# A change to a kernel

A Trainium2 kernel in Tile. Each change is traced through the code before it is run; then its result is given, and at the end why.

## The inputs

From the reference program:

~~~python
D_MODEL = 1024
BATCH = 1
SEQ = 2048
DEPTH = 1
CHUNK = 64
GROUP_W = 512
N_GROUPS = 3
D_MIX = N_GROUPS * GROUP_W
H_A = 4
DH_A = GROUP_W // H_A
CONV_K = 4
POOL_WINDOWS = (2, 4, 8, 16)
N_POOL = len(POOL_WINDOWS)
DC_B = GROUP_W // N_POOL
H_C = 4
DH_C = GROUP_W // H_C
N_MEM = 256
EPS = 1e-6
_SIZES = (2 * GROUP_W, GROUP_W, GROUP_W, GROUP_W, 2 * H_A, GROUP_W, GROUP_W, GROUP_W, GROUP_W)
N_IN = sum(_SIZES)
_OFFS = tuple(int(v) for v in np.cumsum(_SIZES)[:-1])
kernel_name = "hybrid_mlstm_pool_memattn_block"
_drawn_inputs = setup_inputs
def setup_inputs(seed: int = 0) -> dict:
    key = jax.random.key(seed)
    ks = jax.random.split(key, 16)
    nrm = jax.random.normal
    f32 = jnp.float32
    x = nrm(ks[0], (BATCH, SEQ, D_MODEL), f32)
    mem = nrm(ks[1], (BATCH, N_MEM, D_MODEL), f32)
    norm_g = 1.0 + 0.1 * nrm(ks[2], (DEPTH, D_MODEL), f32)
    w_in = nrm(ks[3], (DEPTH, D_MODEL, N_IN), f32) * D_MODEL ** -0.5
    b_i = 0.1 * nrm(ks[4], (DEPTH, H_A), f32)
    b_f = jnp.linspace(3.0, 6.0, H_A, dtype=f32)[None, :] + 0.1 * nrm(ks[5], (DEPTH, H_A), f32)
    b_gates = jnp.concatenate([b_i, b_f], axis=-1)
    conv_w = nrm(ks[6], (DEPTH, CONV_K, 2 * GROUP_W), f32) * CONV_K ** -0.5
    conv_b = 0.02 * nrm(ks[7], (DEPTH, 2 * GROUP_W), f32)
    mlstm_norm_g = 1.0 + 0.1 * nrm(ks[8], (DEPTH, GROUP_W), f32)
    pool_w = nrm(ks[9], (DEPTH, N_POOL, DC_B, DC_B), f32) * DC_B ** -0.5
    pool_scale = 1.0 + 0.1 * nrm(ks[10], (DEPTH, GROUP_W), f32)
    mem_norm_g = 1.0 + 0.1 * nrm(ks[11], (DEPTH, D_MODEL), f32)
    w_mem_kv = nrm(ks[12], (DEPTH, D_MODEL, 2 * GROUP_W), f32) * D_MODEL ** -0.5
    w_out = nrm(ks[13], (DEPTH, D_MIX, D_MODEL), f32) * D_MIX ** -0.5
    final_norm_g = 1.0 + 0.1 * nrm(ks[14], (D_MODEL,), f32)
    return {"x": x, "mem": mem, "norm_g": norm_g, "w_in": w_in, "b_gates": b_gates,
            "conv_w": conv_w, "conv_b": conv_b, "mlstm_norm_g": mlstm_norm_g,
            "pool_w": pool_w, "pool_scale": pool_scale, "mem_norm_g": mem_norm_g,
            "w_mem_kv": w_mem_kv, "w_out": w_out, "final_norm_g": final_norm_g}
def setup_inputs(seed=0):
    import zlib
    import numpy as np
    out = dict(_drawn_inputs(seed))
    spreads = {}
    factors = {'conv_b': 24.902, 'mem_norm_g': 8.0, 'mlstm_norm_g': 4.166, 'pool_scale': 4.37}
    for name, (base, spread) in spreads.items():
        noise = np.random.default_rng([zlib.crc32(name.encode()), seed]).standard_normal(out[name].shape)
        drawn = base * np.exp(spread * noise) if base else spread * noise
        out[name] = __import__('jax').numpy.asarray(drawn.astype(out[name].dtype))
    for name, factor in factors.items():
        out[name] = (out[name] * factor).astype(out[name].dtype)
    return out
~~~

## The kernel

This version passes the check below. Parts that the changes do not touch are left out, as marked.

~~~python
import math
from contextlib import ExitStack
import numpy as np
import concourse.bacc as bacc
import concourse.bass as bass
import concourse.tile as tile
from concourse import mybir
from concourse.bass_utils import run_bass_kernel_spmd
from concourse.masks import make_identity
F32 = mybir.dt.float32
F32R = mybir.dt.float32r
AF = mybir.ActivationFunctionType
ALU = mybir.AluOpType
AX = mybir.AxisListType
P = 128
SEQ = 2048
D = 1024
KD = D // P
NB = 4
BW = SEQ // NB
NT = SEQ // P
H = 4
GW = 512
NMEM = 256
MT = NMEM // P
KO = 3 * GW // P
WINS = (2, 4, 8, 16)
EPS = 1e-6
BIG = 1e30
SC = 1.0 / math.sqrt(P)
HL = 15
C_NG, C_MG, C_CW, C_CB, C_OG, C_RAT, NCOL = 0, 8, 16, 48, 56, 64, 128
FORMS = ("A11", "S2", "A12", "S1", "S3", "S4", "A22")
CH_ORDER = (("A11", "B11", "P", True), ("S2", "T2", "U", True), ("A12", "B21", "P", False),
# ... lines 35 to 41 stand in the diff
    dma_out = nc.scalar.dma_start
    NC_ = NT * H
    def r32(t):
        return t.bitcast(F32)
    now = [0]
    due = []
    def later(n, fn):
        due.append((now[0] + n, fn))
# ... lines 50 to 55 left out
    def flush():
        while due:
            tick()
    def pool(name, bufs=1, side="left"):
        cm = tc.tile_pool(name=name, bufs=bufs, side=side, reuse_waits="tile")
# ... lines 61 to 63 left out
    with ExitStack() as outer:
        cp = outer.enter_context(tc.tile_pool(name="cp", bufs=1))
        dp = outer.enter_context(tc.tile_pool(name="dp", bufs=1, space=bass.MemoryType.DRAM))
        ps = outer.enter_context(tc.tile_pool(name="ps", bufs=2, space=bass.MemoryType.PSUM))
        def const(shape, name, dtype=F32):
            return cp.tile(shape, dtype, name=name, tag=name)
        def bank(shape, tag):
            return ps.tile(list(shape), F32, name=tag, tag=tag, bufs={"mm": 4}.get(tag, 2))
        col = const([P, NCOL], "col")
        ident = const([P, P], "ident")
        ones = const([P, P], "ones")
        mask = const([P, P], "mask")
        mhalf = const([P, 16], "mhalf")
        bgb = const([P, 8], "bgb")
# ... lines 78 to 84 stand in the diff
        halo = const([P, 8, 4], "halo")
        uhalo = const([P, 4, 16], "uhalo")
        e16 = const([P, 8], "e16")
        wgp = const([P, KD * 16 + 112], "wgp", F32R)
        wgn = const([P, 4 * 16 + 112], "wgn", F32R)
        d_qk = [dp.tile([P, 4, 8, P], F32, name=f"d_qk{b}", tag=f"d_qk{b}") for b in range(NB)]
        d_y = [dp.tile([P, 4, 8, P], F32, name=f"d_y{b}", tag=f"d_y{b}") for b in range(NB)]
        d_tok = [dp.tile([4, P, 3 * GW], F32, name=f"d_t{b}", tag=f"d_t{b}") for b in range(NB)]
        d_a = dp.tile([NC_, P], F32, name="d_a", tag="d_a")
        d_e = dp.tile([NC_, P], F32, name="d_e", tag="d_e")
        d_km = dp.tile([P, 2, H, NMEM], F32, name="d_km", tag="d_km")
        d_vm = dp.tile([P, 2, MT, GW], F32, name="d_vm", tag="d_vm")
        V.memset(ones, 1.0)
# ... lines 98 to 103 left out
        xcm, xp = pool("xp", side="right")
        wcm, wb = pool("wb")
        ecm, ep = pool("ep")
        pools = {}
        def misc(shape, name, dtype=F32, tag=None, bufs=None):
            return pools["m"].tile(shape, dtype, name=name, tag=tag or name, bufs=bufs)
        def ev(name, dtype=F32, shape=(P, BW), tag=None):
            tag = tag or (name if name in ("s1", "u2") else "e")
            return ep.tile(list(shape), dtype, name=name, tag=tag, bufs=1 if tag == "e" else 2)
        def small(shape, name):
            return pools["m"].tile(shape, F32, name=name, tag="s" + "_".join(map(str, shape)), bufs=4)
        def xslot(i, shape, name, dtype=F32):
            return xp.tile(shape, dtype, name=name, tag=f"x{i}")
        def mm3(po, ah, al, bh, bl, first, last, pin=False):
            ins = T.matmul(po, ah, bh, start=first, stop=False, skip_group_check=True)
            if pin:
                tc.keep_in_program_order(ins)
            T.matmul(po, ah, bl, start=False, stop=False, skip_group_check=True)
            T.matmul(po, al, bh, start=False, stop=last, skip_group_check=True)
        def rsqrt_mean(dst, src, w, n):
            ms = small([P, 16], "ms")
            V.tensor_scalar(ms[:, :w], src, 1.0 / n, EPS, ALU.mult, ALU.add)
            G.tensor_tensor(dst, ms[:, :w], mhalf[:, :w], ALU.pow)
        def bcast(src_cols, w):
            dg = ev("dg", shape=(P, 4, P))
# ... lines 129 to 135 stand in the diff
        def make_y(s):
            return [[[misc([P, BW], f"y{i}{h}{k}") for k in range(4)] for h in range(2)] for i in range(2)]
        def load_y_raw(s, y, i, h):
            b = 2 * s + i
            for k in range(4):
                dma(y[i][h][k], xT[4 * h + k, :, b * BW:(b + 1) * BW])
        def scale_y(s, y, i, halves=(0, 1)):
            b = 2 * s + i
            if 0 in halves:
                rbs[b] = bcast(rt[:, 4 * b:4 * b + 4], 4)
            rb = rbs[b]
            for h in halves:
                for k in range(4):
                    g = col[:, C_NG + 4 * h + k:C_NG + 4 * h + k + 1]
                    V.scalar_tensor_tensor(y[i][h][k], y[i][h][k], g, rb, ALU.mult, ALU.mult)
        def x_split(f, srcs):
            fi = FORMS.index(f)
            xf[f] = []
            for k in range(4):
                t = xp.tile([P, 2, BW], F32R, name=f"x{f}_{k}", tag=f"x{4 * fi + k}")
                A.activation(t[:, 0], srcs[k], AF.Copy)
                V.tensor_tensor(t[:, 1], srcs[k], r32(t[:, 0]), ALU.subtract)
                xf[f].append(t)
        def x_steps(y):
            (a, b_), (c, d) = y
            e = [misc([P, BW], f"ye{k}") for k in range(4)]
# ... lines 162 to 164 left out
            return {
                "A11": lambda: x_split("A11", a),
                "A12": lambda: x_split("A12", b_),
                "pre": lambda: each(G, e, c, d, ALU.add),
                "S2": lambda: (each(V, c, a, c, ALU.subtract), each(V, a, e, a, ALU.subtract), x_split("S2", a)),
                "S1": lambda: x_split("S1", e),
                "S3": lambda: x_split("S3", c),
                "S4": lambda: (each(G, b_, b_, a, ALU.subtract), x_split("S4", b_)),
                "A22": lambda: x_split("A22", d),
            }
        NWF, NWR = 8, 4
        cache = {}
        class Quad:
            def __init__(self, kind, s, i):
                self.kind, self.s, self.i = kind, s, i
                self.tok = kind == "tok"
                self.order = TOK_ORDER if self.tok else CH_ORDER
# ... lines 182 to 195 stand in the diff
                    return
                i = self.i
                js = {"qk": (2 * i, 2 * i + 1), "att": (12 + i, 16 + i), "pool": (None, 8 + i)}[self.kind]
                for j, ch in enumerate(js):
                    if ch is None:
                        u = wb.tile([P, D], F32, name="wr", tag="wr", bufs=4)
                        dma(u, wuT[i])
                        pwr = wb.tile([P, P], F32, name="pwr", tag="pwr")
                        dma(pwr, pw[:, i])
                    t = wb.tile([P, KD, P], F32, name="wr", tag="wr", bufs=4)
                    if ch is None:
                        for half in range(2):
                            pw_ = bank([P, 4, P], "aux")
                            for k in range(4):
                                o = (4 * half + k) * P
                                T.matmul(pw_[:, k], u[:, o:o + P], pwr, start=True, stop=True)
                            A.activation(t[:, 4 * half:4 * half + 4], pw_, AF.Copy)
                    else:
                        dma(t, wch[ch])
                    B[f"B1{j + 1}"], B[f"B2{j + 1}"] = t[:, 0:4], t[:, 4:8]
# ... lines 216 to 220 left out
            def slot(self, f):
                tag = "wf" if room["wf"] else "wr"
                room[tag] -= 1
                self.held.setdefault(f, []).append(tag)
                return wb.tile([P, 2, 2, 256] if self.tok else [P, 2, 4, P], F32R, name="wf", tag=tag, bufs={"wf": NWF, "wr": NWR}[tag])
            def prep(self, f):
# ... lines 227 to 234 left out
                B = self.raw
                if f == "T2":
# ... lines 237 to 240 left out
                    B["T2"] = t2
                if f == "T3":
                    V.tensor_tensor(B["B12"], B["B22"], B["B12"], ALU.subtract)
                    B["T3"] = B["B12"]
                if f == "N4":
                    G.tensor_tensor(B["B21"], B["B21"], B["T2"], ALU.subtract)
                    B["N4"] = B["B21"]
                src = B[f]
                out, kept = [], []
                for kk in range(self.cost):
                    t = self.slot(f)
                    part = src[:, 2 * kk:2 * kk + 2] if self.tok else src
                    A.activation(t[:, 0], part, AF.Copy)
                    V.tensor_tensor(t[:, 1], part, r32(t[:, 0]), ALU.subtract)
                    out.append(t)
                    if self.kept:
                        n = f"d_{self.kind}{self.i}{f}{kk}"
                        d = dp.tile([P, D], F32, name=n, tag=n)
                        dma(d, r32(t).rearrange("p a b c -> p (a b c)"))
                        kept.append(d)
                cache[self.kind, self.i, f] = kept
                self.views(f, out)
        quads = []
        for s in range(2):
            rest = [x for i in range(4) for x in (("qk", i), ("pool", 3 - i))] + [("att", i) for i in range(4)]
            seq = [("tok", 0)] + rest + [("tok", 2), ("tok", 1)] if s == 0 else [("tok", 1), ("tok", 0)] + rest + [("tok", 2)]
            quads += [Quad(n, s, i) for n, i in seq]
        stream = [(q, f[1]) for q in quads for f in q.order]
        state = {"next": 0, "loaded": 0, "spare": False}
        room = {"wf": NWF, "wr": 0}
        last_raw = max(i for i, q in enumerate(quads) if not (q.s and q.kept))
        spare_from = stream[7 * last_raw + 7]
        def load_upto(q):
# ... lines 274 to 288 stand in the diff
                if n < len(quads) and f == ("N4" if q.tok else "T3"):
                    load_upto(quads[n])
        def used(q, f):
            for tag in q.held.pop(f):
                room[tag] += 1
            pump()
        def run_ch(q, d11, d12, d21, d22, done):
            banks = {}
            s1 = u2 = v = None
            for n, (xfm, wfm, acc, opens) in enumerate(q.order):
                if opens:
                    banks[acc] = bank([P, BW], "pt" if q.kind != "att" and acc in "UW" else "mm")
                pp = banks[acc]
                for k in range(4):
                    wh, wl = q.forms[wfm][k]
                    mm3(pp, wh, wl, xf[xfm][k][:, 0], xf[xfm][k][:, 1], opens and k == 0, k == 3, pin=q.kind == "att" and k == 0)
                if n == 0:
                    s1 = ev("s1")
                    A.activation(s1, pp, AF.Copy)
                elif n == 1:
                    u2 = ev("u2")
                    V.tensor_tensor(u2, pp, s1, ALU.add)
                elif n == 2:
                    if d11 is not None:
                        A.activation(d11, pp, AF.Copy)
                    done(0, pp)
                elif n == 3:
                    v = s1
                    V.tensor_tensor(v, pp, u2, ALU.add)
                elif n == 4:
                    V.tensor_tensor(d22, pp, v, ALU.add)
                    done(3, pp)
                elif n == 5:
# ... lines 322 to 328 left out
        def run_tok(q, step=None, pinned=False):
# ... lines 330 to 336 left out
            for n, (xfm, wfm, acc, opens) in enumerate(q.order):
# ... lines 338 to 342 left out
                for bk in range(2):
                    pp = banks[acc][bk]
                    for r in range(2):
                        sl = slice((2 * bk + r) * P, (2 * bk + r + 1) * P)
                        for k in range(4):
                            wh, wl = q.forms[wfm][k]
                            xt = xf[xfm][k]
                            mm3(pp[:, r], xt[:, 0, sl], xt[:, 1, sl], wh, wl, opens and k == 0 and r == 0, k == 3,
                                pin=k == 0 and (opens and r == 1 or pinned and r == 0))
# ... lines 352 to 385 left out
        def gates(s):
            g1, g2 = bank([P, BW], "aux"), bank([P, BW], "aux")
            gs = [ev(f"gs{i}", tag="u2") for i in range(2)]
            def prod(pp, f, wt, k0, first, last):
                for k in range(4):
                    w = wt[:, (k0 + k) * 16:(k0 + k) * 16 + P]
                    T.matmul(pp, w, xf[f][k][:, 0], start=first and k == 0, stop=False, skip_group_check=True)
                    T.matmul(pp, w, xf[f][k][:, 1], start=False, stop=last and k == 3, skip_group_check=True)
# ... lines 394 to 396 left out
            prod(g2, "S3", wgn, 0, True, False)
            prod(g1, "A12", wgp, 4, False, True)
            V.tensor_copy(gs[0][0:16], g1[0:16])
            prod(g2, "A22", wgp, 4, False, True)
            V.tensor_tensor(gs[1][0:16], g2[0:16], ga[0:16], ALU.add)
            def finish_gates():
                for i in range(2):
                    b = 2 * s + i
                    pg = bank([P, 4, 8], "aux")
                    for t in range(4):
                        T.matmul(pg[:, t], gs[i][0:16, t * P:(t + 1) * P], e16[0:16], start=True, stop=True)
                    V.tensor_tensor(gat[:, 4 * b:4 * b + 4], pg, bgb.unsqueeze(1).to_broadcast([P, 4, 8]), ALU.add)
# ... lines 409 to 414 stand in the diff
                t = xslot(24 + i, [P, 2, 2, NMEM], f"mhl{i}", F32R)
                mhl.append(t)
                for q in range(2):
                    k = 2 * i + q
# ... lines 419 to 424 stand in the diff
            A.activation(xr, xr, AF.Square, accum_out=dst)
        def block_rows(b):
            for t in range(4 * b, 4 * b + 4):
                square_rows(xn[t * P:(t + 1) * P], ssq[:, t:t + 1], (4, 5, 16, 17)[t % 4])
        nmw = [0]
        def mem_w(src, shape):
            n = nmw[0] % 2
            nmw[0] += 1
            raw = xslot(18 + n, shape, "mwraw")
            dma(raw, src)
            hi = xslot(20 + 2 * n, shape, "mwh", F32R)
            lo = xslot(21 + 2 * n, shape, "mwl", F32R)
            A.activation(hi, raw, AF.Copy)
            V.tensor_tensor(lo, raw, r32(hi), ALU.subtract)
            return hi, lo
        pkm = []
        def mem_k(h, W):
# ... lines 442 to 448 stand in the diff
            raw = xslot(12 + h % 2, [P, NMEM], "kmt")
            V.tensor_tensor(raw, pp, rmb, ALU.mult)
            hl = xslot(14 + h % 2, [P, 2, NMEM], "kmhl", F32R)
            A.activation(hl[:, 0], raw, AF.Copy)
            V.tensor_tensor(hl[:, 1], raw, r32(hl[:, 0]), ALU.subtract)
            dma_out(d_km[:, :, h], r32(hl))
# ... lines 455 to 469 stand in the diff
                    V.tensor_tensor(hl[:, 1], raw, r32(hl[:, 0]), ALU.subtract)
                    dma_out(d_vm[:, :, i], r32(hl))
        mcm, pools["m"] = pool("m0")
# ... lines 473 to 514 stand in the diff
        dma(bgb, bg.partition_broadcast(P))
        wgr = misc([P, KD, 8], "wgr")
        dma(wgr, wgt)
        wv = wgp[:, 0:KD * 16].rearrange("p (k c) -> p k c", k=KD)
# ... lines 519 to 541 stand in the diff
                t, jj = ts[j], 2 * q.i + j
# ... lines 543 to 549 stand in the diff
                def end():
                    A.activation(c, c, AF.Silu)
                    for i in range(2):
                        dma_out(d_qk[2 * s + i][:, :, jj, :], c[:, i * BW:(i + 1) * BW].rearrange("p (a b) -> p a b", a=4))
                for i in range(3):
                    later(i + 1, lambda i=i: tap(2 - i))
                later(5, end)
            def done(n, pp):
                if n == 1:
                    later(1, lambda: finish_ch(1))
                if n == 2:
                    later(1, lambda: finish_ch(0))
            run_ch(q, ts[0][:, 3:3 + BW], ts[1][:, 3:3 + BW], ts[0][:, 3 + BW:], ts[1][:, 3 + BW:], done)
        def row_norms(t):
            xr = misc([P, D], "xnr")
            dma(xr, xn[t * P:(t + 1) * P])
            A.activation(xr, xr, AF.Square, accum_out=ssq[:, t:t + 1])
        def gate_stats():
# ... lines 568 to 589 left out
            def s1():
                for dst, t in ((igT, igc), (lfT, lf)):
                    pt = bank([NC_, P], "aux")
# ... lines 593 to 597 left out
            def s2():
                pt = bank([1, 2, NC_], "aux")
                T.matmul(pt[:, 0], bT[:, P - 1:P], ident[:NC_, :NC_], start=True, stop=True)
                T.matmul(pt[:, 1], cm[:, P - 1:P], ident[:NC_, :NC_], start=True, stop=True)
                V.tensor_copy(rows[:, 0:2], pt)
# ... lines 603 to 610 left out
            def s3():
                pt = bank([P, NC_], "aux")
                T.matmul(pt, ones[0:1], dc, start=True, stop=True)
                A.activation(decay, pt, AF.Exp)
                pt = bank([NC_, 1], "aux")
                T.matmul(pt, mp_, ones[0:1, 0:1], start=True, stop=True)
                V.tensor_copy(mpc[:NC_], pt)
# ... lines 618 to 624 left out
                dma(d_a, Am)
                dma(d_e, Em)
            def s4():
                pt = bank([P, 3, NC_], "aux")
                for i, t in enumerate((aT, wT, fl)):
                    T.transpose(pt[:, i], t, ident[:NC_, :NC_])
                V.tensor_copy(tcols, pt)
            for i, f in enumerate((s1, s2, s3, s4)):
                later(3 * i + 3, f)
# ... lines 634 to 640 stand in the diff
            V.tensor_tensor(ql, src, r32(qh), ALU.subtract)
            pes, pts, tt = [], [], []
            def scores(half):
                pS = bank([P, 2, NMEM], "aux")
                for i in range(2):
                    sl = slice((2 * half + i) * P, (2 * half + i + 1) * P)
                    mm3(pS[:, i], qh[:, sl], ql[:, sl], kv["kmh"][:, h], kv["kml"][:, h], True, True)
                nm = small([P, 2], "nmx")
                V.tensor_reduce(nm, pS, AX.X, ALU.max)
                V.tensor_scalar(nm, nm, -SC, None, ALU.mult)
                pe = misc([P, 2, NMEM], "pe", bufs=2)
                sm = small([P, 2], "smx")
                for i in range(2):
                    A.activation(pe[:, i], pS[:, i], AF.Exp, scale=SC, bias=nm[:, i:i + 1], accum_out=sm[:, i:i + 1])
                V.reciprocal(sm, sm)
                for i in range(2):
                    V.tensor_scalar(pe[:, i], pe[:, i], sm[:, i:i + 1], None, ALU.mult)
                pes.append(pe)
            def transposes(half):
                if half == 0:
                    pts.extend(bank([P, BW], "pt") for _ in range(MT))
                for m in range(MT):
                    for i in range(2):
                        o = (2 * half + i) * P
                        T.transpose(pts[m][:, o:o + P], pes[half][:, i, m * P:(m + 1) * P], ident)
                if half == 1:
                    for m in range(MT):
                        th = misc([P, BW], "th", F32R, bufs=2)
                        tl = misc([P, BW], "tl", F32R, bufs=2)
                        A.activation(th, pts[m], AF.Copy)
                        V.tensor_tensor(tl, pts[m], r32(th), ALU.subtract)
                        tt.append((th, tl))
            def pv():
                po = bank([P, BW], "aux")
                sl = slice(h * P, (h + 1) * P)
# ... lines 676 to 686 stand in the diff
            q1 = ev("q1")
            def done(n, pp):
                if n == 0:
                    attend(h, 2 * s, pp, zs[0])
                elif n == 1:
                    A.activation(zs[0], zs[0], AF.Silu)
# ... lines 693 to 699 stand in the diff
            win = WINS[g]
            L = 2 * BW
            u = misc([P, HL + L], "uext")
            z = misc([P, L], "zb")
            if s == 0:
                G.memset(u[:, 0:HL], 0.0)
            else:
                G.tensor_copy(u[:, 0:HL], uhalo[:, g, 0:HL])
            def sums():
# ... lines 709 to 711 left out
                def add(step):
                    src = cur[0]
                    t = misc([P, HL + L], "usum", bufs=2)
                    o = HL - (win - 2 * step)
                    V.tensor_tensor(t[:, o:], src[:, o:], src[:, o - step:HL + L - step], ALU.add)
                    cur[0] = t
                def diff():
                    src = cur[0]
                    if s == 0:
                        V.tensor_tensor(src[:, HL:HL + 16], src[:, HL:HL + 16], col[:, C_RAT + 16 * g:C_RAT + 16 * g + 16], ALU.mult)
                    p = src[:, HL:]
                    V.scalar_tensor_tensor(p, p, 1.0 / win, u[:, HL:], ALU.mult, ALU.subtract)
                def end():
                    V.tensor_tensor(z, cur[0][:, HL:], z, ALU.mult)
                    for i in range(2):
                        dma(d_y[2 * s + i][:, :, g, :], z[:, i * BW:(i + 1) * BW].rearrange("p (a b) -> p a b", a=4))
                n = win.bit_length() - 1
                for i in range(n):
                    (add if i == 0 else lambda st: later(i, lambda: add(st)))(1 << i)
                later(n, diff)
                later(n + 1, end)
            def done(n, pp):
                if n == 1:
                    A.activation(z[:, 0:BW], z[:, 0:BW], AF.Silu)
                elif n == 3:
                    A.activation(z[:, BW:], z[:, BW:], AF.Silu)
                elif n == 2:
                    later(1, sums)
            run_ch(q, u[:, HL:HL + BW], z[:, 0:BW], u[:, HL + BW:], z[:, BW:], done)
        def row_norms(t):
            xr = misc([P, D], "xnr")
            dma(xr, xn[t * P:(t + 1) * P])
# ... lines 744 to 755 stand in the diff
                pooling(next(it))
            if not s:
                rsqrt_mean(rt[:, 8:16], ssq[:, 8:16], 8, D)
            flush()
            close(mcm)
        def attention_stage(s, step=None):
# ... lines 762 to 769 stand in the diff
            run_tok(next(it), step, pinned=True)
            flush()
            close(mcm)
        kv = {}
        mixed_stage(0)
        attention_stage(0)
        mcm, pools["m"] = pool("m4")
        y = make_y(1)
        for i in range(2):
            for h in range(2):
                load_y_raw(1, y, i, h)
        xs = x_steps(y)
        old = dict(xf)
        new = {}
        def turn(n):
            if n == 0:
                scale_y(1, y, 0)
                scale_y(1, y, 1)
                xs["pre"]()
            else:
                f = TOK_ORDER[n - 1][0]
                xf.clear()
                xs[f]()
# ... lines 793 to 795 left out
        run_tok(next(it), turn)
        xs["A22"]()
        new["A22"] = xf["A22"]
        xf.update(new)
        run_tok(next(it))
        run_tok(next(it))
        flush()
        close(mcm)
        korder = [8, 7, 9, 6, 10, 5, 11, 4, 0, 1, 2, 3]
        wslots = [8, 10, 4, 6, 12, 14, 16, 18, 20, 22, 24, 26]
        woh, wol = {}, {}
        def prep_wo(i):
# ... lines 808 to 814 stand in the diff
                A.activation(woh[k], raw, AF.Copy)
                V.tensor_tensor(wl, raw, r32(woh[k]), ALU.subtract)
            else:
                g = col[:, C_OG + k:C_OG + k + 1]
                A.activation(woh[k], raw, AF.Copy, scale=g)
                V.scalar_tensor_tensor(wl, raw, g, r32(woh[k]), ALU.mult, ALU.subtract)
        def load_y(c):
            b, cc = divmod(c, 4)
            yr = xp.tile([P, 8, P], F32, name="yr", tag="x0")
            dma(yr, d_y[b][:, cc])
            yh = xp.tile([P, 8, P], F32R, name="ybh", tag=f"x{1 + c % 2}")
            yl = (fp if c % 2 else xp).tile([P, 8, P], F32R, name="ybl", tag="ybl" if c % 2 else "x3")
            A.activation(yh, yr, AF.Copy)
            G.tensor_tensor(yl, yr, r32(yh), ALU.subtract)
            return yh, yl
        def last_step(n):
            if n == 2:
                ybs[0] = load_y(0)
            elif n > 2:
# ... lines 834 to 844 left out
        def out_k(c, i, ys, cols_=(0, 1)):
# ... lines 846 to 862 left out
        def load_chunk(c, dma=nc.sync.dma_start):
            b, cc = divmod(c, 4)
# ... lines 865 to 872 left out
            if c < NV:
                vts.append(sp.tile([P, H, P + 1], F32, name=f"vt{c}", tag=f"vt{c}", bufs=1))
# ... lines 875 to 880 left out
        def cell(c):
# ... lines 882 to 925 left out
            def s_h():
# ... lines 927 to 935 left out
                sq = st([P, P], "sq")
# ... lines 937 to 964 left out
        def finish(c, xr):
# ... lines 966 to 970 left out
            for n in range(2):
                sl = slice(n * 512, (n + 1) * 512)
# ... lines 973 to 978 left out
            if last:
                for n in range(2):
                    sl = slice(n * 512, (n + 1) * 512)
# ... lines 982 to 1024 left out
def _layout(inp):
    f = lambda n: np.asarray(inp[n])
    x, mem = f("x")[0], f("mem")[0]
    win, wkv, wout = f("w_in")[0], f("w_mem_kv")[0], f("w_out")[0]
    cc = np.ascontiguousarray
    def chtile(w, c0):
        return w[:, c0:c0 + P].reshape(KD, P, P).transpose(1, 0, 2).reshape(P, D)
    chs = [j * P for j in range(8)] + [o + j * P for o in (3080, 3592, 4104) for j in range(4)]
    wch = np.stack([chtile(win, c) for c in chs]).reshape(20, P, KD, P)
    def moving(w, nk):
        kk = w.shape[0] // P // nk
        return w.reshape(kk, nk, P, w.shape[1]).transpose(0, 2, 1, 3).reshape(kk, P, nk * w.shape[1])
    wtok = np.stack([win[:, 1024 + 512 * n:1536 + 512 * n].reshape(2, 4, P, 2, 256).transpose(0, 3, 2, 1, 4).reshape(2, 2, P, 1024) for n in range(3)])
    wgt = win[:, 2560:2568].reshape(KD, P, 8).transpose(1, 0, 2)
    wkm = np.stack([chtile(wkv, h * P) for h in range(H)]).reshape(H, P, KD, P)
    wvm = moving(wkv[:, GW:], 2).reshape(4, P, 2, GW)
    tr = lambda v, n: v.reshape(n, P).T
    ratio = np.array([[w / min(t + 1, w) for t in range(16)] for w in WINS], x.dtype).reshape(1, 64)
    cols = np.concatenate([
        tr(f("norm_g")[0], KD), tr(f("mem_norm_g")[0], KD),
        f("conv_w")[0].reshape(4, 8, P).transpose(2, 1, 0).reshape(P, 32), tr(f("conv_b")[0], 8),
        tr(f("mlstm_norm_g")[0], 4), tr(f("pool_scale")[0], 4), np.broadcast_to(ratio, (P, 64))], axis=1)
# ... lines 1047 to 1053 stand in the diff
    }
def kernel(**inputs):
    arrays = {f"in_{n}_dram": a for n, a in _layout(inputs).items()}
    nc = bacc.Bacc("TRN2", target_bir_lowering=False, num_devices=1, dynamic_dma_scratch_size=1024)
    args = [nc.dram_tensor(n, a.shape, mybir.dt.from_np(a.dtype), kind="ExternalInput").ap() for n, a in arrays.items()]
    out = nc.dram_tensor("out_0_dram", (SEQ, D), F32, kind="ExternalOutput").ap()
    with tile.TileContext(nc, schedule_with_timeline_sim=True) as tc:
        hybrid_block(tc, *args, out)
    r = run_bass_kernel_spmd(nc, [arrays], core_ids=[0])
    return r.results[0]["out_0_dram"].reshape(1, SEQ, D)
~~~

## The check

Each version is built for the chip and then run in the instruction-level simulator with its race detector on. The run must end, and the outputs must be finite and agree with the reference within bounds. A version can fail by a data race, a semaphore race, a deadlock, NaN or inf, wrong values, a read of memory that it has not written, or a refusal by the build. The simulator fills memory that was never written with NaN and refuses most reads of bytes that still belong to an earlier tile. Tile gives a tile its slot at its first write; tiles of one tag take their slots in the order in which the code first writes them, while other ready work may be reordered; a deadlock over slots is found when the kernel is built.

## Change 1, to the kernel above

~~~diff
--- before.py
+++ after.py
@@ -35,7 +35,7 @@
             ("S1", "T1", "V", True), ("S3", "T3", "W", True), ("S4", "B22", "V", False), ("A22", "N4", "W", False))
 TOK_ORDER = (("A11", "B11", "P", True), ("A12", "B21", "P", False), ("S2", "T2", "U", True),
              ("S1", "T1", "V", True), ("S3", "T3", "W", True), ("S4", "B22", "V", False), ("A22", "N4", "W", False))
-def hybrid_block(tc, xT, xn, memn, memT, wch, wuT, wtok, wgt, wkm, wvm, wo, pw, cols, bg, gf, out):
+def hybrid_block(tc, xT, xn, memT, wch, wuT, wtok, wgt, wkm, wvm, wo, pw, cols, bg, gf, out):
     nc = tc.nc
     V, A, G, T = nc.vector, nc.scalar, nc.gpsimd, nc.tensor
     dma = nc.sync.dma_start
@@ -78,7 +78,6 @@
         rt = const([P, NT], "rt")
         ssq = const([P, NT], "ssq")
         rm = const([P, MT], "rm")
-        ssm = const([P, MT], "ssm")
         gat = const([P, NT, 8], "gat")
         tcols = const([P, 3, NC_], "tcols")
         decay = const([P, NC_], "decay")
@@ -129,7 +128,7 @@
             for i in range(w):
                 V.tensor_scalar(dg[:, i], ident, src_cols[:, i:i + 1], None, ALU.mult)
             pb = bank([P, 4, P], "aux")
-            T.matmul(pb[:, :w], ones, dg[:, :w], start=True, stop=True)
+            tc.keep_in_program_order(T.matmul(pb[:, :w], ones, dg[:, :w], start=True, stop=True))
             return pb[:, :w].rearrange("p a b -> p (a b)")
         xf = {}
         rbs = {}
@@ -182,14 +181,17 @@
                 self.cost = 2 if self.tok else 1
                 self.forms = {}
                 self.held = {}
+                self.raw = {}
                 self.kept = not (self.tok and i == 0)
-            def load(self):
+            def load(self, cols_=(0, 1)):
                 if self.s and self.kept:
                     return
-                B = self.raw = {}
+                B = self.raw
                 if self.tok:
-                    for h in range(2):
-                        for j in range(2):
+                    for j in range(2):
+                        for h in range(2):
+                            if f"B{h + 1}{j + 1}" in B or j not in cols_:
+                                continue
                             t = wb.tile([P, 4, 256], F32, name="wr", tag="wr", bufs=4)
                             dma(t.rearrange("p a b -> p (a b)"), wtok[self.i, h, j])
                             B[f"B{h + 1}{j + 1}"] = t
@@ -274,15 +276,16 @@
             while state["loaded"] <= quads.index(q):
                 quads[state["loaded"]].load()
                 state["loaded"] += 1
-        def pump():
-            while state["next"] < len(stream):
+        def pump(only=None):
+            while state["next"] < len(stream) if only is None else state["next"] < only:
                 q, f = stream[state["next"]]
                 if (q, f) == spare_from and not state["spare"]:
                     state["spare"] = True
                     room["wr"] += NWR
                 if room["wf"] + room["wr"] < q.cost:
                     return
-                load_upto(q)
+                if only is None:
+                    load_upto(q)
                 q.prep(f)
                 state["next"] += 1
                 n = quads.index(q) + 1
@@ -409,6 +412,7 @@
             return finish_gates
         mhl = []
         def mem_load():
+            pr = bank([P, MT], "pt")
             for i in range(4):
                 raw = xslot(8 + i, [P, 2, NMEM], "mraw")
                 dma(raw, memT[2 * i:2 * i + 2].rearrange("k p m -> p k m"))
@@ -419,6 +423,13 @@
                     g = col[:, C_MG + k:C_MG + k + 1]
                     A.activation(t[:, 0, q], raw[:, q], AF.Copy, scale=g)
                     V.scalar_tensor_tensor(t[:, 1, q], raw[:, q], g, r32(t[:, 0, q]), ALU.mult, ALU.subtract)
+                    sq = xslot(6 + q, [P, NMEM], "msq")
+                    A.activation(sq, raw[:, q], AF.Square)
+                    for m in range(MT):
+                        ins = T.matmul(pr[:, m:m + 1], sq[:, m * P:(m + 1) * P], ones[:, 0:1],
+                                       start=k == 0 and m == 0, stop=k == KD - 1, skip_group_check=True)
+                        tc.keep_in_program_order(ins)
+            rsqrt_mean(rm, pr, MT, D)
         def square_rows(src, dst, slot):
             xr = xslot(slot, [P, D], "rows")
             dma(xr, src)
@@ -442,7 +453,7 @@
             pp = bank([P, NMEM], "mm")
             for k in range(KD):
                 t = mhl[k // 2]
-                mm3(pp, W[0][:, k], W[1][:, k], t[:, 0, k % 2], t[:, 1, k % 2], k == 0, k == KD - 1)
+                mm3(pp, W[0][:, k], W[1][:, k], t[:, 0, k % 2], t[:, 1, k % 2], k == 0, k == KD - 1, pin=k == 0)
             pkm.append(pp)
         def mem_k_out(h):
             pp = pkm[h]
@@ -455,15 +466,15 @@
         pvm = []
         def mem_v(q, W):
             if q == 0:
-                pvm.extend(bank([P, GW], "pt") for _ in range(MT))
+                pvm.extend(bank([P, GW], "aux") for _ in range(MT))
             for i in range(MT):
                 for kk in range(2):
                     k = 2 * q + kk
                     sl = slice(i * P, (i + 1) * P)
-                    mm3(pvm[i], mhl[q][:, 0, kk, sl], mhl[q][:, 1, kk, sl], W[0][:, kk], W[1][:, kk], k == 0, k == KD - 1)
+                    mm3(pvm[i], mhl[q][:, 0, kk, sl], mhl[q][:, 1, kk, sl], W[0][:, kk], W[1][:, kk], k == 0, k == KD - 1, pin=kk == 0)
             if q == 3:
                 for i in range(MT):
-                    raw = xslot(18 + i, [P, GW], "vmt")
+                    raw = xslot(20 + i, [P, GW], "vmt")
                     V.tensor_scalar(raw, pvm[i], rm[:, i:i + 1], None, ALU.mult)
                     hl = xslot(24 + i, [P, 2, GW], "vmhl", F32R)
                     A.activation(hl[:, 0], raw, AF.Copy)
@@ -473,42 +484,27 @@
         dma(col, cols)
         y = make_y(0)
         xs = x_steps(y)
-        W = []
         mem_load()
-        W.append(mem_w(wkm[0], [P, KD, P]))
+        W = [mem_w(wkm[0], [P, KD, P])]
         block_rows(0)
         rsqrt_mean(rt[:, 0:4], ssq[:, 0:4], 4, D)
         W.append(mem_w(wkm[1], [P, KD, P]))
         load_y_raw(0, y, 0, 0)
+        quads[0].load((0,))
         mem_k(0, W[0])
         W.append(mem_w(wkm[2], [P, KD, P]))
-        load_upto(quads[0])
-        load_y_raw(0, y, 0, 1)
-        for i in range(MT):
-            square_rows(memn[i * P:(i + 1) * P], ssm[:, i:i + 1], 6 + i)
-        rsqrt_mean(rm, ssm, MT, D)
-        mem_k(1, W[1])
         scale_y(0, y, 0, (0,))
         xs["A11"]()
-        pump()
-        rmb = misc([P, NMEM], "rmb")
-        A.activation(rmb, bcast(rm, MT), AF.Copy)
-        mem_k_out(0)
-        mem_k_out(1)
-        W.append(mem_w(wkm[3], [P, KD, P]))
-        mem_k(2, W[2])
-        mem_k_out(2)
+        pump(2)
+        mem_k(1, W[1])
+        load_y_raw(0, y, 0, 1)
         scale_y(0, y, 0, (1,))
         xs["A12"]()
-        Wv = [mem_w(wvm[0], [P, 2, GW])]
-        mem_k(3, W[3])
-        mem_k_out(3)
-        Wv.append(mem_w(wvm[1], [P, 2, GW]))
         block_rows(1)
         rsqrt_mean(rt[:, 4:8], ssq[:, 4:8], 4, D)
-        for h in range(2):
-            load_y_raw(0, y, 1, h)
-        scale_y(0, y, 1)
+        load_y_raw(0, y, 1, 0)
+        rmb = misc([P, NMEM], "rmb")
+        Wv = []
         V.tensor_tensor(e16[0:16], ident[0:16, 0:8], ident[0:16, 8:16], ALU.add)
         V.memset(r32(wgp[:, KD * 16:]), 0.0)
         V.memset(r32(wgn[:, 4 * 16:]), 0.0)
@@ -519,23 +515,44 @@
         A.activation(wv[:, :, 0:8], wgr, AF.Copy)
         V.tensor_tensor(wv[:, :, 8:16], wgr, r32(wv[:, :, 0:8]), ALU.subtract)
         V.tensor_scalar(wgn[:, 0:64], r32(wgp[:, 0:64]), -1.0, None, ALU.mult)
-        def first_step(n):
-            if n < 2:
-                for i in range(2):
-                    def go(q=2 * n + i):
-                        mem_v(q, Wv[q])
-                        if q < 2:
-                            Wv.append(mem_w(wvm[q + 2], [P, 2, GW]))
-                    later(i + 1, go)
-            for f in (("pre", "S2"), ("S1",), (), ("S3",), ("S4",), ("A22",), ())[n]:
-                xs[f]()
+        def first(n):
+            if n == 1:
+                A.activation(rmb, bcast(rm, MT), AF.Copy)
+                mem_k_out(0)
+                mem_k_out(1)
+                mem_k(2, W[2])
+                mem_k_out(2)
+                W.append(mem_w(wkm[3], [P, KD, P]))
+                load_y_raw(0, y, 1, 1)
+                load_upto(quads[0])
+            elif n == 2:
+                scale_y(0, y, 1)
+                xs["pre"]()
+                Wv.append(mem_w(wvm[0], [P, 2, GW]))
+            elif n == 3:
+                mem_k(3, W[3])
+                mem_k_out(3)
+                Wv.append(mem_w(wvm[1], [P, 2, GW]))
+                xs["S2"]()
+            elif 4 <= n < 8:
+                mem_v(n - 4, Wv[n - 4])
+                if n < 6:
+                    Wv.append(mem_w(wvm[n - 2], [P, 2, GW]))
+            for m, f in ((5, "S1"), (6, "S3"), (8, "S4"), (10, "A22")):
+                if n == m:
+                    xs[f]()
+        for n in range(12):
+            later(n + 1, lambda n=n: first(n))
         it = iter(quads)
-        run_tok(next(it), first_step)
+        run_tok(next(it), pinned=True)
         flush()
         close(mcm)
-        def conv(q):
+        def conv_tiles():
+            return ([misc([P, 3 + 2 * BW], "text", bufs=2) for _ in range(2)],
+                    [misc([P, 2 * BW], "cacc", bufs=2) for _ in range(2)])
+        def conv(q, tiles=None):
             s = q.s
-            ts = [misc([P, 3 + 2 * BW], "text", bufs=2) for _ in range(2)]
+            ts, cs = tiles or conv_tiles()
             for j in range(2):
                 V.tensor_copy(ts[j][:, 0:3], halo[:, 2 * q.i + j, 0:3])
             def finish_ch(j):
@@ -543,7 +560,7 @@
                 if s == 0:
                     V.tensor_copy(halo[:, jj, 0:3], t[:, 2 * BW:2 * BW + 3])
                 w = lambda i: col[:, C_CW + 4 * jj + i:C_CW + 4 * jj + i + 1]
-                c = misc([P, 2 * BW], "cacc", bufs=2)
+                c = cs[j]
                 A.activation(c, t[:, 3:], AF.Identity, scale=w(3), bias=col[:, C_CB + jj:C_CB + jj + 1])
                 def tap(i):
                     V.scalar_tensor_tensor(c, t[:, i:i + 2 * BW], w(i), c, ALU.mult, ALU.add)
@@ -634,7 +651,7 @@
         def emit_y(slot, b, pp, z):
             V.tensor_tensor(z, pp, z, ALU.mult)
             dma(d_y[b][:, :, slot, :], z.rearrange("p (a b) -> p a b", a=4))
-        def attend(h, b, src, z, gap=1):
+        def attend(h, b, src, z):
             qh = misc([P, BW], "qh", F32R, bufs=2)
             ql = misc([P, BW], "ql", F32R, bufs=2)
             A.activation(qh, src, AF.Copy)
@@ -676,11 +693,11 @@
                 for m in range(MT):
                     mm3(po, kv["vmh"][:, m, sl], kv["vml"][:, m, sl], tt[m][0], tt[m][1], m == 0, m == MT - 1)
                 emit_y(4 + h, b, po, z)
-            later(gap, lambda: scores(0))
-            later(2 * gap, lambda: scores(1))
-            later(3 * gap, lambda: transposes(0))
-            later(4 * gap, lambda: transposes(1))
-            later(6 * gap, pv)
+            later(2, lambda: scores(0))
+            later(3, lambda: scores(1))
+            later(5, lambda: transposes(0))
+            later(6, lambda: transposes(1))
+            later(8, pv)
         def attention(q):
             s, h = q.s, q.i
             zs = [misc([P, BW], "z", bufs=3) for _ in range(2)]
@@ -693,7 +710,7 @@
                 elif n == 3:
                     A.activation(zs[1], zs[1], AF.Silu)
                 else:
-                    attend(h, 2 * s + 1, q1, zs[1], 2 if h == 3 else 1)
+                    attend(h, 2 * s + 1, q1, zs[1])
             run_ch(q, None, zs[0], q1, zs[1], done)
         def pooling(q):
             s, g = q.s, q.i
@@ -744,12 +761,13 @@
             A.activation(xr, xr, AF.Square, accum_out=ssq[:, t:t + 1])
         def mixed_stage(s):
             mcm, pools["m"] = pool(f"m1{s}")
+            tiles = conv_tiles()
             later(1, gates(s))
             if s:
                 tick()
                 gate_stats()
             for i in range(4):
-                conv(next(it))
+                conv(next(it), tiles if i == 0 else None)
                 if not s:
                     row_norms(8 + 2 * i)
                     row_norms(9 + 2 * i)
@@ -762,8 +780,8 @@
             mcm, pools["m"] = pool(f"m2{s}")
             kmhl = misc([P, 2, H, NMEM], "kmhl", F32R)
             vmhl = misc([P, 2, MT, GW], "vmhl", F32R)
-            dma(r32(kmhl), d_km)
-            dma(r32(vmhl), d_vm)
+            dma_out(r32(kmhl), d_km)
+            dma_out(r32(vmhl), d_vm)
             kv["kmh"], kv["kml"], kv["vmh"], kv["vml"] = kmhl[:, 0], kmhl[:, 1], vmhl[:, 0], vmhl[:, 1]
             for _ in range(4):
                 attention(next(it))
@@ -808,7 +826,10 @@
             k = korder[i]
             wl = xp.tile([P, D], F32R, name=f"wol{k}", tag=f"x{wslots[i] + 1}")
             woh[k] = xp.tile([P, D], F32R, name=f"woh{k}", tag=f"x{wslots[i]}")
-            raw = xp.tile([P, D], F32, name="woraw", tag=f"x{2 - 2 * (i % 2)}")
+            if i < 8:
+                raw = xp.tile([P, D], F32, name="woraw", tag=f"x{2 - 2 * (i % 2)}")
+            else:
+                raw = wb.tile([P, D], F32, name="woraw", tag="wr", bufs=4)
             wol[k] = wl
             dma(raw, wo[k])
             if k >= 8:
@@ -1047,7 +1068,7 @@
     wuT = win[:, 2568:3080].T.reshape(4, P, D)
     pw = f("pool_w")[0].transpose(1, 0, 2)
     return {
-        "xT": cc(x.T.reshape(KD, P, SEQ)), "xn": cc(x), "memn": cc(mem), "memT": cc(mem.T.reshape(KD, P, NMEM)),
+        "xT": cc(x.T.reshape(KD, P, SEQ)), "xn": cc(x), "memT": cc(mem.T.reshape(KD, P, NMEM)),
         "wch": cc(wch), "wuT": cc(wuT), "wtok": cc(wtok), "wgt": cc(wgt), "wkm": cc(wkm), "wvm": cc(wvm),
         "wo": cc(wout.reshape(KO, P, D)), "pw": cc(pw), "cols": cc(cols),
         "bg": cc(f("b_gates")[0]), "gf": cc(f("final_norm_g")),
~~~

### Trace

1. Hunks in diff order.
- Signature, `ssm`, `_layout`: `memn` and `ssm` are removed.
- `bcast`: its matmul is kept in program order.
- `Quad.load`: takes `cols_` and skips raw tiles already present. `pump(only)` is a bounded prep.
- `mem_load`: squares into x6/x7 and sums over partitions with matmuls into `pr`, a "pt" bank.
- `mem_k`, `mem_v`: pinned. `pvm` moves from "pt" to "aux", `vmt` from x18/x19 to x20/x21.
- Prologue: work moves to `first(n)`, queued by `later(n + 1, ...)` before a pinned `run_tok`.
- `conv`: tiles are created earlier.
- `attend`: delays are 2, 3, 5, 6, 8 ticks.
- `kmhl`/`vmhl` loads go to the ACT queue.
- `prep_wo`: `raw` comes from "wr" for i >= 8.

2. Arguments. `_layout` now yields xT, xn, memT, wch, wuT, wtok, wgt, wkm, wvm, wo, pw, cols, bg, gf, which is the new parameter order exactly. Printed code has no remaining reader of `memn` or `ssm`.

3. Is the memory norm correct? For each k, `sq[:, m*P:(m+1)*P]` is the stationary operand [128,128] and `ones[:, 0:1]` the moving one, so `pr[:, m]` gains the sum over 128 channels for each memory token. Eight values of k give the 1024-channel sum, and `rsqrt_mean(rm, pr, MT, D)` divides by D. The squares use unscaled `raw`, as the norm needs.

4. Can start on only `k == 0 and m == 0` corrupt column 1? The Trainium skill's PSUM page states that a first matmul clears the written bits of the whole bank in its quadrants, and that a matmul without the flag overwrites where the bit is clear. Column 1 at k=0 therefore overwrites, and k=1..7 add to both columns. Program order is kept by `tc.keep_in_program_order(ins)`. VectorE reads `pr` and GpSimd sees only `ms` in SBUF, so operands are legal. `ones` is written by `V.memset(ones, 1.0)` earlier.

5. x6/x7: k=0 uses x6, k=1 x7, k=7 x7. Each tile's readers (two matmuls) are emitted before its successor. S2 takes x4..x7 later, at n=3. No reader follows its replacement.

6. Partial load. `load((0,))` brings B11 and B21. `pump(2)` preps stream entries 0 and 1, which are B11 and B21 in `TOK_ORDER`. Cost is 2 each, so room goes 8 to 4. `load_upto` adds B12 and B22 because of the `in B` test: four "wr" tiles in four buffers. Could T2 be prepped before B12 arrives? Only `pump()` without `only` reaches it, and that calls `load_upto(q)` first.

7. mem_w slots. Even loads use x18/x20/x21, odd ones x19/x22/x23.
- wkm2 is loaded after `mem_k(0)`, and wkm3 at n=1 after `mem_k(1)`.
- wvm0 at n=2 follows `mem_k(2)` at n=1; wvm1 at n=3 follows `mem_k(3)`.
- wvm2 at n=4 follows `mem_v(0)`; wvm3 at n=5 follows `mem_v(1)`.
- `vmt` at n=7 takes x20/x21, last read by `mem_v(2)` at n=6.
- `vmhl` takes x24/x25, whose `mhl[0]`, `mhl[1]` were last read at n=4 and n=5.
Every last reader is written before the next tenant.

8. Splits against the same slots: S1 (x12..15) at n=5 follows `mem_k_out(3)` at n=3. S3 (x16..19) at n=6 follows the wvm3 raw load at n=5. S4 (x20..23) at n=8 follows `vmt`. A22 (x24..27) at n=10 follows `vmhl`. A12 (x8..11) follows `mraw`.

9. Are the splits available to `run_tok` in time? Lines 330 to 342 and 352 to 385 hide the ticks. With two ticks per form, `first(3)` falls at tick 4 before form 2 (S2), S1 at 6 before form 3, S3 at 7 before form 4, S4 at 9 before form 5 and A22 at 11 before form 6. The removed step's `later(i + 1, go)` pairs fit two ticks per form. This is plausible but unprinted.

10. Value order in y: `pre` computes e from c and d at n=2, after `scale_y(0, y, 1)`. S2 then rewrites c and a, S4 uses the new a, and A11 was split beforehand. Half 1 of block 1 is loaded at n=1. `rbs` is filled because halves defaults to (0, 1).

11. PSUM "mm": pk0, pk1, then P (if it uses "mm") fills four. At n=1 `mem_k_out(0)` and `(1)` are emitted before `mem_k(2)`. pk3 at n=3 is released at n=3. `rmb` is written just before its first reader.

12. "aux": `pvm` holds both banks from n=4 to n=7. Uses by `bcast` are at n=1 and n=2. Another taker is the pool load inside `load_upto`. Preps run: T2, T1, T3 after form 0; B22 after 1; N4 after 2, loading qk 0, which needs no bank; qk's T3 comes after form 5, loading the pool quad. With two ticks per form that is near tick 12, past tick 8. The order closes it.

13. `attend`. First calls come at form 2 and the second at form 6, so spacings are 4 and 3 if each form ticks once. The next `th` write is at +9 against `pv` at +8. `pe` reuse lands in the same tick as its last reading transposes, which were queued first. "z" with 3 buffers: the fourth write at about t=12 finds the first z released at t=10.

14. The last attend runs into the pinned `run_tok`. Its two "pt" banks live from +5 to +6, near form 2, where U may open "pt". Could U's pinned matmul wait for a transpose behind it? The bank tags and ticks are in omitted lines. The earlier delays, 6 and 8 for h == 3, spanned the same area for longer. The transposes carry no pin, so they can go ahead. Open, not a demonstrated cycle.

15. `conv_tiles` earlier changes only tile() calls; slots come at first write. The ACT-queue loads follow `flush()` and pool closing, and Tile tracks the d_km and d_vm writes.

16. `prep_wo` for i >= 8 writes x20 and above, freed by S4 and A22 of the final quad, so its splits fall late, when at most N4's two pieces could hold "wr". The shape fits the 4 KiB slot. Whether `wb` is still open stands in omitted lines.

17. No printed line shows a fault. The riskiest new accesses are the "pt" banks of the last attend beside U and the long hold of "aux" by `pvm`; the latter closes through `if q == 3` at n=7, before any further aux user. A pass is forecast, with a slot deadlock as the main alternative.

Verdict before the run: it passes the check (chance of passing: 66 in 100).

### Result

The version passed the check. It also gave the right result on a Trainium2 chip.

## Why change 1 passed

A near version deadlocked:

~~~text
DeadlockException: Deadlock detected!
Tile pwr_1432 (needed by I-1433, InstDMACopy from kernel.py::206) is waiting for a slot of tag 'pwr' (without tag= or offset=, a tile's tag is its name) of pool 'wb' (bufs=1); all of that tag's slots are held by pwr_1042.
Tile mm_459 (needed by I-460, InstMatmult from kernel.py::117) is waiting for a slot of tag 'mm' (without tag= or offset=, a tile's tag is its name) of pool 'ps' (bufs=4); all of that tag's slots are held by mm_239, mm_305, mm_379, mm_380.
Tile mwraw_702 (needed by I-703, InstDMACopy from kernel.py::445) is waiting for a slot of tag 'x18' of pool 'xp' (bufs=1); all of that tag's slots are held by mwraw_564.
[cut]
~~~

From that version to this one:

~~~diff
--- before.py
+++ after.py
@@ -475,5 +475,5 @@
             if q == 3:
                 for i in range(MT):
-                    raw = xslot(18 + i, [P, GW], "vmt")
+                    raw = xslot(20 + i, [P, GW], "vmt")
                     V.tensor_scalar(raw, pvm[i], rm[:, i:i + 1], None, ALU.mult)
                     hl = xslot(24 + i, [P, 2, GW], "vmhl", F32R)
@@ -518,8 +518,9 @@
         def first(n):
             if n == 1:
+                A.activation(rmb, bcast(rm, MT), AF.Copy)
+                mem_k_out(0)
+                mem_k_out(1)
                 mem_k(2, W[2])
-                A.activation(rmb, bcast(rm, MT), AF.Copy)
-                for h in range(3):
-                    mem_k_out(h)
+                mem_k_out(2)
                 W.append(mem_w(wkm[3], [P, KD, P]))
                 load_y_raw(0, y, 1, 1)
~~~

The tightest place is the four "mm" banks at `first(1)`. `pk0` and `pk1` hold two, and the message's `mm_379` and `mm_380`, likely P's pair, hold the others. So `mem_k(2)` needs a bank that `mem_k_out(0)` or `mem_k_out(1)` frees, and both read `rmb`, made by `bcast(rm, MT)`.

Both matmuls are pinned: `pin=k == 0` in `mem_k` and `tc.keep_in_program_order` in `bcast`. The near version wrote `mem_k(2, W[2])` first. Its pinned matmul waited for a bank, the `bcast` matmul could not pass it, and so `rmb` and the release never came. The message shows this: `mm_459` waits while `mm_239`, `mm_305`, `mm_379`, `mm_380` hold every slot. The `mwraw_702` and `pwr_1432` waits are likely downstream. This version writes `rmb`, `mem_k_out(0)` and `mem_k_out(1)` before `mem_k(2)`.

The slot hunk closes a second likely cycle, which the printed part of the message does not name. S3 takes x16 to x19 at n=6 and `gates` still reads it after `run_tok`. `vmt` in x18 and x19 at n=7 would wait for that while `pvm` holds both "aux" banks that `gates` needs. In x20 and x21 `vmt` precedes S4, written at n=8. That fault alone was not run.

That slots are granted at first write is stated under The check; that pinned order is kept is read from `tc.keep_in_program_order` and fits the message.

The trace in hindsight. The forecast was right. Step 11 decided it: two outputs come before `mem_k(2)`, with four "mm" banks held. It did not say why that order matters, namely that in the other order the `bcast` matmul would be pinned behind the `mem_k` matmul. Step 8 noted S4 after `vmt`, but no step saw that x18 and x19 would collide with the live S3.



Steps 9, 11, 12, 13, 14, 15 and 16 rested partly on left-out lines or a guess. The pass settles for this build that the ticks in 9 fit and that 14's "pt" banks and 16's `wb` form no deadlock. The message supports 11's guess that P uses "mm".

To carry over. When matmuls are pinned in program order, check for each one that waits for a PSUM slot that the release of that slot does not depend on a pinned matmul written after it; and when a scratch tile borrows a tag, check that its latest earlier tenant is not read by work that needs banks the scratch tile would free.
